# A change to a kernel

A Trainium2 kernel in raw Bass. Each change is traced through the code before it is run; then its result is given, and at the end why.

## The inputs

From the reference program:

~~~python
D_MODEL = 1024
BATCH = 1
SEQ = 256
DEPTH = 2
D_MIX = D_MODEL
SSD_WIDTH = D_MIX // 2
SSD_HEAD_DIM = 64
SSD_HEADS = SSD_WIDTH // SSD_HEAD_DIM
SSD_GROUPS = 2
SSD_STATE = 64
SSD_CONV = 4
SSD_CONV_DIM = SSD_WIDTH + 2 * SSD_GROUPS * SSD_STATE
SSD_CHUNK = 128
DT_MIN = 0.001
DT_MAX = 0.1
HGRN_WIDTH = D_MIX // 4
HGRN_HEAD_DIM = 64
HGRN_HEADS = HGRN_WIDTH // HGRN_HEAD_DIM
HGRN_CHUNK = 16
GATE_FLOOR = 1e-30
RET_WIDTH = D_MIX // 4
RET_HEAD_DIM = 64
RET_HEADS = RET_WIDTH // RET_HEAD_DIM
RET_CHUNK = 128
ROPE_BASE = 10000.0
IN_WIDTHS = (SSD_WIDTH, SSD_CONV_DIM, SSD_HEADS,
             HGRN_WIDTH, HGRN_WIDTH, HGRN_WIDTH, HGRN_WIDTH,
             RET_WIDTH, RET_WIDTH, RET_WIDTH, RET_WIDTH)
D_IN = SSD_WIDTH + SSD_CONV_DIM + SSD_HEADS + 4 * HGRN_WIDTH + 4 * RET_WIDTH
N_GROUPS = 4
EXPERTS_PER_GROUP = 8
N_EXPERTS = N_GROUPS * EXPERTS_PER_GROUP
TOP_K = 2
D_EXPERT = D_MODEL // 4
ADA_SCALE = 0.5
EPS = 1e-6
N_MIXERS = 2
N_A = (DEPTH + 1) // 2
def setup_inputs(seed=0):
    out = dict(first_inputs(seed))
    for name, value in second_inputs(seed + 1).items():
        if name != "x":
            out[name + "_2"] = value
    return out
def setup_inputs(seed=0):
    import zlib
    import numpy as np
    out = dict(_drawn_inputs(seed))
    spreads = {}
    factors = {'norm_ffn_g': 2.729,
     'conv_b': 3.522,
     'ssd_norm_g': 4.012,
     'hgrn_lower_bounds': 6.0,
     'hgrn_norm_g': 6.261,
     'b_grp': 5.473,
     'b_exp': 3.978,
     'ffn_conv_b_2': 6.947,
     'rg_conv_b_2': 4.184,
     'rg_ba_2': 51.11,
     'rg_bx_2': 21.554,
     'gla_b_alpha_2': 8.0}
    for name, (base, spread) in spreads.items():
        noise = np.random.default_rng([zlib.crc32(name.encode()), seed]).standard_normal(out[name].shape)
        drawn = base * np.exp(spread * noise) if base else spread * noise
        out[name] = jnp.asarray(drawn.astype(out[name].dtype))
    for name, factor in factors.items():
        out[name] = (out[name] * factor).astype(out[name].dtype)
    return out
~~~

## The kernel

This version passes the check below. Parts that the changes do not touch are left out, as marked.

~~~python
from contextlib import ExitStack, nullcontext
import numpy as np
import concourse.bass as bass
from concourse import mybir
F32 = mybir.dt.float32
U32 = mybir.dt.uint32
ALU = mybir.AluOpType
ACT = mybir.ActivationFunctionType
AX = mybir.AxisListType
P = 128
D = 1024
T = 256
KT = D // P
# ... lines 14 to 24 left out
RG_BLOCKS, RG_CONV, RG_C = 4, 4, 8.0
GLA_HEADS, GLA_DK, GLA_DV, GLA_RANK, GLA_TAU = 4, 128, 256, 16, 16.0
D_FF = ((8 * D // 3 + 127) // 128) * 128
FT = D_FF // P
# ... lines 29 to 53 left out
OFFSET, _at = {}, 0
for _name, _width in COLS.items():
    OFFSET[_name] = _at
# ... lines 57 to 62 stand in the diff
IN_WIDTHS = {"hf": 256, "hq": 256, "bc": 256, "dt": SSD_HEADS, "rq": 256, "xs0": 256, "rk": 256, "xs1": 256, "tok": 512,
             "hg": 256, "rg": 256, "z0": 256, "z1": 256}
CONV_AT = {"bc": 4, "xs0": 0, "xs1": 2}
# ... lines 66 to 82 left out
class Signal:
    def __init__(self, sem, places):
        self.sem, self.n, self.places = sem, 0, places
    def tick(self, *events):
        self.n += 1
        return self.mark(*events)
    def mark(self, *events):
        for event in events:
            self.places[event] = (self.sem, self.n)
# ... lines 92 to 95 left out
    def then_inc(self, sem, n):
        return self
    def wait_ge(self, sem, n):
        return self
# ... lines 100 to 112 left out
def weight_order():
    out = [("ada", 0, i) for i in range(4)]
    for l in range(DEPTH):
# ... lines 116 to 121 left out
        beside = {("in", l, "tok"): 4, ("in", l, "rg"): 5, ("in", l, "z1"): 6, ("out", l, 1): 7, ("gate_up", l, 0, 0): 8,
                  ("gate_up", l, 0, 1): 9, ("gate_up", l, 0, 2): 10, ("gate_up", l, 0, 3): 11}
        for key in main:
            if key in beside:
                out.append(("ada", l, beside[key]))
            elif key in [("gate_up", l, max(p, 1), 1) for p in MOE_ADA]:
                i = MOE_ADA.index(key[2] if key[2] > 1 else 0)
                out.append(("ada", 1, i) if l == 0 else ("ada_2", 0, i))
            out.append(key)
    out += [("rg_in", 0, 2), ("ada_2", 0, 4), ("rg_in", 0, 3), ("rg_gates", 0, 0), ("ada_2", 0, 5), ("rg_in", 0, 0), ("ada_2", 0, 6)]
    out += [("rg_in", 0, 1), ("ada_2", 0, 7), ("rg_out", 0, 0), ("ada_2", 0, 8), ("rg_out", 0, 1), ("ada_2", 0, 9)]
    later = [("ada_2", 0, 10), ("ada_2", 0, 11)] + [("ada_2", 1, i) for i in range(12)]
    for c in range(FT // 2):
        out += later[c - 3:c - 2] * (c >= 3) + [("ffn_up", 0, c)]
    for m in range(KT):
        out += later[8 + m:9 + m] + [("ffn_down", 0, m)]
    out += [("gla_in", 0, i) for i in (1, 0, 2, 3, 4, 5)] + [("gla_out", 0, 0), ("gla_out", 0, 1)]
# ... lines 139 to 141 left out
    def __init__(self, tensor, size, at=0):
        self.tensor, self.size, self.at = tensor, size, at
    def take(self, *shape):
        n = int(np.prod(shape))
        ap = self.tensor[:, self.at:self.at + n]
        self.at += n
        assert self.at <= self.size, self.at
        if len(shape) == 2:
            return ap.rearrange("p (a b) -> p a b", b=shape[1])
        if len(shape) == 3:
            return ap.rearrange("p (a b c) -> p a b c", b=shape[1], c=shape[2])
        return ap
class MixerSpace:
    def __init__(self, a, beside):
        take = a.take
        self.conv, self.o, self.mixed = take(6, T), take(4, T), take(4, T)
        self.silu_z, self.sig_hg, self.silu_rg = take(4, T), take(2, T), take(2, T)
        self.v_tok, self.xs_tok = take(2, 512), take(2, 512)
# ... lines 160 to 165 left out
        self.cols8, self.sq = take(4, 8), take(4, T)
        self.ra, self.rb = self.silu_z[:, 0:2, :], self.silu_z[:, 2:4, :]
        self.rs = beside[:, 0:4 * TRI].rearrange("p (n t) -> p n t", n=4)
        self.expo = beside[:, 0:4 * T].rearrange("p (n t) -> p n t", n=2)
        self.both = beside[:, 4 * T:8 * T].rearrange("p (n t) -> p n t", n=2)
class MoeSpace:
    def __init__(self, a):
        take = a.take
# ... lines 174 to 192 left out
        a.at = mark
# ... lines 194 to 196 left out
class RgSpace:
    def __init__(self, a):
        take = a.take
        self.xc, self.gate = take(KT, T), take(KT, T)
        self.r, self.i, self.decay, self.mult = take(KT, T), take(KT, T), take(KT, T), take(KT, T)
class GlaSpace:
    def __init__(self, a):
        take = a.take
        self.q, self.k, self.cum = take(4, T), take(4, T), take(4, T)
        self.v_tok, self.silu_r = take(2, D), take(KT, T)
        self.z, self.lgt, self.ones_row = take(T), take(4, T), take(T)
# ... lines 208 to 213 stand in the diff
class Levels:
    halves = LEVELS + [P]
    def __init__(self, tag, space, q, k, cum, heads, nt):
        self.tag, self.q, self.k, self.cum, self.heads, self.nt = tag, q, k, cum, heads, nt
        self.scores, self.expo, self.both = space.scores, space.expo, space.both
# ... lines 219 to 230 left out
        half = self.halves[n]
# ... lines 232 to 237 left out
def two_stacks_kernel(nc, weights, table, x_in, out):
    with ExitStack() as ctx:
# ... lines 240 to 243 left out
        RING_UNITS, ADA_UNITS = 8, 2
        ARENA = 17408
# ... lines 246 to 259 left out
        banks = [ctx.enter_context(nc.psum_tensor(f"bank{i}", [P, 512], F32)) for i in range(8)]
# ... lines 261 to 264 left out
        PE = Signal(sem("s_tensor"), places)
        V = Signal(sem("s_vector"), places)
        S = Signal(sem("s_scalar"), places)
# ... lines 268 to 274 left out
        def at(*event):
            if counting[0]:
                return places.get(event, (s_out, 1))
            return places[event]
# ... lines 279 to 282 left out
        owner, unit, offset, beside, counts = [None] * RING_UNITS, 0, 0, [None] * ADA_UNITS, [0, 0]
        for key in order:
# ... lines 285 to 307 left out
        def piece(key, nk):
            start, n, _ = where[number[key]]
            return ring[:, start:start + n].rearrange("p (k n) -> p k n", k=nk)
        def col(name, i=0, n=1, parts=P):
            o = OFFSET[name] + i
            return tab[0:parts, o:o + n]
        mix = MixerSpace(Arena(arena, ARENA), squares_flat)
        mo = MoeSpace(Arena(arena, ARENA))
        rg = RgSpace(Arena(arena, ARENA))
        gl = GlaSpace(Arena(arena, ARENA))
        ff = FfnSpace(Arena(arena, ARENA))
        hg_levels = [Levels(("hg", l), mix, mix.hq, mix.hk, mix.cum_f, [(n // 2, 64 * (n % 2), 64) for n in range(4)], 2)
                     for l in range(DEPTH)]
        gla_levels = Levels(("gla",), gl, gl.q, gl.k, gl.cum, [(n, 0, P) for n in range(4)], 4)
        ident, ones = col("ident", 0, P), col("ones", 0, P)
        mean_all, mean_256, mean_head = col("mean_all", 0, P), col("mean_256", 0, P), col("mean_head", 0, P)
        dt_u, dt_e, dt, cum = [mix.dts[:, n, :] for n in range(4)]
# ... lines 325 to 328 left out
        def pairs(bank):
            return bank.rearrange("p (a t) -> p a t", t=T)
# ... lines 331 to 338 left out
        ROT = {"mix": (0, 1), "rg": (0, 1, 2, 3), "gla": (0, 1, 2, 3), "ffn": (0, 1, 3, 5, 6, 7)}
        STAGES = [("mix", 0), ("moe", 0), ("mix", 1), ("moe", 1), ("rg", 0), ("ffn", 0), ("gla", 1), ("ffn", 1)]
        NORM_OF = {("mix", 0): 0, ("moe", 0): 1, ("mix", 1): 2, ("moe", 1): 3, ("rg", 0): 5, ("ffn", 0): 7,
# ... lines 342 to 347 left out
        def tensor_program(pe):
            def feature_bank(w, m0, ncols, rhs, nk, bank, *events, norm=None):
                tiles = -(-ncols // P)
                for m in range(m0, min(m0 + 2, tiles)):
                    width = min(P, ncols - m * P)
                    for k in range(nk):
                        if norm is not None and m == m0:
                            pe.wait_ge(*at("h", norm, k))
                        ins = pe.matmul(bank[0:width, (m - m0) * T:(m - m0 + 1) * T], w[:, k, m * P:m * P + width],
                                        rhs[:, k, :], start=(k == 0), stop=(k == nk - 1))
                ins.then_inc(*PE.tick(*events))
            def token_bank(w, b, bank, *events):
                for k in range(KT):
                    ins = pe.matmul(bank[:, :], h[:, k, b * P:(b + 1) * P], w[:, k, :], start=(k == 0),
                                    stop=(k == KT - 1))
                ins.then_inc(*PE.tick(*events))
# ... lines 364 to 368 left out
            def ada_sum(j, bank, banks_used=1):
                acc = ada_acc[:, 512 * (j % 2):512 * (j % 2) + 512]
                pe.wait_ge(*at("ada_scaled", j))
                if j >= banks_used:
                    pe.wait_ge(*at("ada", j - banks_used))
                for m in range(4):
                    ins = pe.matmul(bank[:, m:m + 1], acc[:, m * P:(m + 1) * P], col("one"), start=True, stop=True)
                ins.then_inc(*ADA_SUM.tick(("ada_sum", j)))
# ... lines 377 to 379 left out
            def weighted_values(bank, rows, cols, v, g384, *events):
                pe.matmul(bank[rows, cols:cols + T], v[0], g384[:, 0:T], start=True, stop=False)
                pe.matmul(bank[rows, cols + P:cols + T], v[1], g384[:, T:TRI], start=False,
                          stop=True).then_inc(*PE.tick(*events))
# ... lines 384 to 398 left out
            def in_halves(l):
                for n, u in enumerate(UNITS):
                    tokens = u in ("tok0", "tok1")
                    key = ("in", l, "tok" if tokens else u)
                    w = piece(key, KT)
                    bank = mix_bank(u)
                    pe.wait_ge(*landed(*key))
                    if n >= 2:
                        pe.wait_ge(*at("in_free", l, UNITS[n - 2]))
                    parts, width = (1, IN_WIDTHS[u]) if u == "dt" else (2, P)
                    for part in range(parts):
                        for k in range(4 * part, 4 * part + 4) if tokens else range(KT):
                            if tokens:
                                b = int(u[-1])
                                ins = pe.matmul(bank[:, :], h[:, k, b * P:(b + 1) * P], w[:, k, :], start=(k == 0),
                                                stop=(k == KT - 1))
                            else:
                                if n == 0 and part == 0:
                                    pe.wait_ge(*at("h", NORM_OF["mix", l], k))
                                ins = pe.matmul(bank[0:width, part * T:(part + 1) * T], w[:, k, part * P:part * P + width],
                                                h[:, k, :], start=(k == 0), stop=(k == KT - 1))
                        if part == parts - 1:
                            ins.then_inc(*PE.tick(("in", l, u), *[("used", *key)] * (u != "tok0")))
                        yield
# ... lines 423 to 609 left out
            def gathered_experts(l):
# ... lines 611 to 710 left out
                def down(p):
# ... lines 712 to 717 left out
                    for f in range(2):
                        for c in range(2):
                            for j in range(2):
# ... lines 721 to 723 left out
                                if f == 1 and c == 1:
                                    ins.then_inc(*DOWN.tick(("used", "down", l, 2 * p + j), ("down", l, p)))
# ... lines 726 to 734 left out
                def scatter(i, groups):
                    for j in range(2):
                        m = 2 * i + j
                        for n in groups:
                            ins = pe.matmul(moe_out(m), mo.y_group[n][:, m * P:(m + 1) * P],
                                            mo.pick_t[:, n, :], start=(n == 0 and j == 0), stop=(n == N_GROUPS - 1),
                                            skip_group_check=True)
# ... lines 742 to 780 left out
            def dense_experts(l):
# ... lines 782 to 795 left out
                for e in range(N_EXPERTS + 1):
                    if e < N_EXPERTS:
# ... lines 798 to 802 left out
                        for base, bank in ((0, banks[0]), (FE, banks[1])):
                            for m in range(2):
                                for k in range(KT):
# ... lines 806 to 810 left out
                                    if base and m == 1 and k % 2 == 1 and k < KT - 1 and e % 2 == 1:
                                        ins.then_inc(*GATE_UP.tick(("used", *key)))
# ... lines 813 to 816 left out
                            else:
                                ins.then_inc(*GATE_UP.tick(("used", *key), ("d_up", l, e)))
                    if e > 0:
# ... lines 820 to 829 left out
                        ins.then_inc(*DOWN.tick(("d_down", l, j), ("used", *key)))
                    if e % 2 == 0 and e // 2 - 1 in MOE_ADA:
                        ada_sum(12 * (l + 1) + MOE_ADA.index(e // 2 - 1), banks[2])
            def moe(l):
                settle_stage(("moe", l))
                for k in range(KT):
                    pe.wait_ge(*at("h", NORM_OF["moe", l], k))
# ... lines 837 to 872 left out
                PE.n = n0 + top
                PE.mark(("experts", l))
                norm = NORM_OF["moe", l] + 1
# ... lines 876 to 888 stand in the diff
                            g = 2 * c + half - 1
                            mean_square(norm, (2 * g, 2 * g + 1), banks[4])
                mean_square(norm, (6, 7), banks[4])
            def rglru():
                settle_stage(("rg", 0))
                u = 0
                for c in range(2):
                    key = ("rg_in", 0, 2 + c)
                    pe.wait_ge(*landed(*key))
                    for half in range(2):
# ... lines 899 to 933 stand in the diff
                settle_stage(("gla", 1))
                w_z = col("gla_w_z", 0, KT * GLA_RANK).rearrange("p (k n) -> p k n", k=KT)
                for k in range(KT):
                    pe.wait_ge(*at("h", NORM_OF["gla", 1], k))
# ... lines 938 to 940 left out
                pe.wait_ge(*at("gla_z_copy"))
                for m in range(4):
                    ins = pe.matmul(banks[5 + m // 2][:, (m % 2) * T:(m % 2 + 1) * T],
# ... lines 944 to 969 stand in the diff
                        pe.wait_ge(*at("level_factors", lv.tag, n))
# ... lines 971 to 992 stand in the diff
                settle_stage(("ffn", l))
                n = NORM_OF["ffn", l]
                ids = ROT["ffn"]
                u = 0
                for c in range(FT // 2):
                    key = ("ffn_up", l, c)
                    pe.wait_ge(*landed(*key))
                    for half in range(2):
                        if u >= 6:
                            pe.wait_ge(*at("ffn_free", l, u - 6))
                        feature_bank(piece(key, KT), 2 * half, 512, h, KT, banks[ids[u % 6]], ("ffn_up", l, u),
                                     *[("used", *key)] * half, norm=None if u else n)
# ... lines 1005 to 1016 stand in the diff
                    if l == 0 and m < 7 and m % 2 == 0:
                        ada_sum(44 + m // 2, banks[2])
# ... lines 1019 to 1036 left out
        def vector_program(vec):
            def prev():
                if V.n:
                    vec.wait_ge(*V.now())
            def tt(o, a, b, op, *events):
                prev()
                vec.tensor_tensor(o, a, b, op).then_inc(*V.tick(*events))
# ... lines 1044 to 1049 left out
            def stt(o, a, s, b, op0, op1, *events):
                prev()
                vec.scalar_tensor_tensor(out=o, in0=a, scalar=s, in1=b, op0=op0, op1=op1).then_inc(*V.tick(*events))
# ... lines 1053 to 1055 left out
            def copy(o, a, *events):
                prev()
                vec.tensor_copy(o, a).then_inc(*V.tick(*events))
# ... lines 1059 to 1067 left out
            def settle_stage(stage):
                for e in ("p", "s", "g"):
                    vec.wait_ge(*at("end", e, *before(stage)))
            def ada_scale(j, ks=range(KT)):
                name, l, i = ADA_KEYS[j]
                acc = ada_acc[:, 512 * (j % 2):512 * (j % 2) + 512]
                c_at = 8 if name == "ada_2" else 0
                if j == 0:
                    vec.wait_ge(*at("c_act"))
                if j >= 2:
                    vec.wait_ge(*at("ada_sum", j - 2))
                for k in ks:
                    key = (name, l, i, k // 4)
                    w = piece(key, 4)[:, k % 4, :]
                    if k % 4 == 0 or k == ks[0]:
                        vec.wait_ge(*landed(*key))
                    events = [("used", *key)] * (k % 4 == 3) + [("ada_scaled", j)] * (k == KT - 1)
                    if k == 0:
                        vec.tensor_scalar(acc, w, c_act[:, c_at:c_at + 1], None, ALU.mult).then_inc(*ADA.tick())
                        continue
                    vec.wait_ge(*ADA.now())
                    vec.scalar_tensor_tensor(out=acc, in0=w, scalar=c_act[:, c_at + k:c_at + k + 1], in1=acc,
                                             op0=ALU.mult, op1=ALU.add).then_inc(*ADA.tick(*events))
            def ada_bias(j, bank):
                name, l, i = ADA_KEYS[j]
                bias = col("b_ada" if name == "ada" else "b_ada_2", 48 * l + 4 * i, 4)
                vec.wait_ge(*at("ada_sum", j))
                vec.tensor_tensor(mods[:, 4 * j:4 * j + 4], bank[:, 0:4], bias, ALU.add).then_inc(*ADA.tick(("ada", j)))
# ... lines 1096 to 1109 left out
            def level_exponents(lv, n):
                half = lv.halves[n]
                cv, _, _, ev, _ = lv.views(n)
                mid = cv[:, :, half - 1:half].broadcast_to([P, lv.nt * T // (2 * half), half])
                if n >= 2:
                    vec.wait_ge(*at("level_exp", lv.tag, n - 2))
                tt(ev[:, :, 0:half], mid, cv[:, :, 0:half], ALU.subtract)
                tt(ev[:, :, half:], cv[:, :, half:], mid, ALU.subtract, ("level_diff", lv.tag, n))
            def level_factors(lv, n):
                half = lv.halves[n]
                _, qv, kv, ev, bv = lv.views(n)
                vec.wait_ge(*at("level_exp", lv.tag, n))
# ... lines 1122 to 1126 left out
            def level_place(lv, n, pair):
# ... lines 1128 to 1133 left out
                for g, members, blocks in lv.of(n):
                    vec.wait_ge(*at("level", lv.tag, n, g))
                    m0, step, count = members[0], members[1] - members[0], len(members)
                    for at_, b in enumerate(blocks):
                        cols = P if n == 7 else b * T
                        dst = lv.scores[:, m0:m0 + step * (count - 1) + 1:step, cols:cols + P]
# ... lines 1140 to 1142 left out
                        if n == 7:
                            copy(dst, data, *events)
                        else:
                            vec.wait_ge(*at("level_zero", lv.tag))
# ... lines 1147 to 1157 stand in the diff
                level_place(lv, 7, pair)
            def mixer(l):
                settle_stage(("mix", l))
# ... lines 1161 to 1164 left out
                def bias(i):
# ... lines 1166 to 1300 left out
                norm = NORM_OF["mix", l] + 1
# ... lines 1302 to 1417 left out
            def moe(l):
# ... lines 1419 to 1486 left out
                norm = NORM_OF["moe", l] + 1
# ... lines 1488 to 1491 left out
            def square_y(n, y, m, count, ready):
                vec.wait_ge(*at(*ready))
# ... lines 1494 to 1503 left out
            def rglru():
# ... lines 1505 to 1512 left out
                ts(sp[:, 8:16], sp[:, 8:16], RG_C, None, ALU.mult, None, ("rg_sp",))
                for u in range(4):
# ... lines 1515 to 1535 stand in the diff
                    tt(rg.xc[:, tiles, :], rg.gate[:, tiles, :], rg.r[:, tiles, :], ALU.mult, ("rg_gated", g))
                ada_bias(31, banks[6])
                ada_scale(32)
# ... lines 1539 to 1546 left out
            def gla():
# ... lines 1548 to 1554 left out
                stt(gl.ab[:, :, :], gl.lgt[:, :, :], -1.0, gl.lgt[:, :, :], ALU.mult, ALU.max, ("gla_abs",))
                vec.wait_ge(*at("gla_log"))
                stt(gl.lgt[:, :, :], gl.lgt[:, :, :], 0.0, gl.ab[:, :, :], ALU.min, ALU.subtract)
# ... lines 1558 to 1576 stand in the diff
                    square_y(n, y, 2 * g, 2, ("proj_copy", "gla", g))
                gated_residual(n, mod(3), y, col("norm_g_2", 5 * 8, 8), 16, 47)
                V.mark(("end", "v", "gla", 1))
            def conv_ffn(l):
                settle_stage(("ffn", l))
                ids = ROT["ffn"]
# ... lines 1583 to 1647 left out
        def scalar_program(sc):
            def prev():
                if S.n:
                    sc.wait_ge(*S.now())
            def act(o, a, func, *events, scale=1.0, bias=None):
                b = bias if bias is not None else 0.0
                if bias is None and func != ACT.Copy:
                    b = col("zero", parts=a.shape[0])
                prev()
                sc.activation(o, a, func, bias=b, scale=scale).then_inc(*S.tick(*events))
            def copy(o, a, *events):
                prev()
                sc.activation(o, a, ACT.Copy, bias=0.0, scale=1.0).then_inc(*S.tick(*events))
            def settle_stage(stage):
                for e in ("p", "v", "g"):
                    sc.wait_ge(*at("end", e, *before(stage)))
            def logs():
                sc.preload_act_table_set("natural_log_exp_and_others")
# ... lines 1666 to 1675 left out
            def square_x(n, k, count, ready):
                if ready is not None:
                    sc.wait_ge(*at(*ready))
# ... lines 1679 to 1685 left out
            def level_exp(lv):
                for n in range(8):
                    sc.wait_ge(*at("level_diff", lv.tag, n))
                    act(lv.expo[:, n % 2, :], lv.expo[:, n % 2, :], ACT.Exp, ("level_exp", lv.tag, n))
                    yield
            def mixer(l):
# ... lines 1692 to 1694 left out
                exps = level_exp(lv)
# ... lines 1696 to 1713 left out
                def decay(n):
# ... lines 1715 to 1719 left out
                    act(dec[:, T:TRI], banks[3][:, P:T], ACT.Relu, ("spread_read", l, n), scale=-1.0,
                        bias=mix.cols8[:, 1, n:n + 1])
# ... lines 1722 to 1786 left out
                norm = NORM_OF["mix", l] + 1
# ... lines 1788 to 1846 left out
            def moe(l):
# ... lines 1848 to 1861 left out
                with sc.If(flag > 0):
                    dense_experts(l)
                    sc.wait_ge(*S.now())
                    sc.sem_inc(S.sem, n0 + S_ARM - S.n)
                S.n = n0
                with sc.Else():
                    gathered_experts(l)
                    sc.wait_ge(*S.now())
                    sc.sem_inc(S.sem, n0 + S_ARM - S.n)
                S.n = n0 + S_ARM
                norm = NORM_OF["moe", l] + 1
# ... lines 1873 to 1876 left out
            def project_out(stage, y):
                logs()
                for g in range(4):
                    sc.wait_ge(*at("proj", stage, g))
                    copy(y[:, 2 * g:2 * g + 2, :], pairs(banks[g][:, :]), ("proj_copy", stage, g))
# ... lines 1882 to 1885 left out
            def rglru():
# ... lines 1887 to 1890 left out
                act(sp[:, 0:8], sp[:, 0:8], ACT.Ln, ("lam_log",), bias=col("one"))
                sc.preload_act_table(ACT.Sigmoid)
                for u in range(4):
# ... lines 1894 to 1904 stand in the diff
                for m in range(KT):
                    act(rg.decay[:, m, :], rg.r[:, m, :], ACT.Exp, scale=sp[:, m:m + 1])
                    act(rg.mult[:, m, :], rg.r[:, m, :], ACT.Tanh, ("rg_tanh",), scale=sp[:, 8 + m:9 + m])
# ... lines 1908 to 1920 left out
            def gla():
                settle_stage(("gla", 1))
                sc.wait_ge(*at("gla_abs"))
# ... lines 1924 to 1965 stand in the diff
            def conv_ffn(l):
                settle_stage(("ffn", l))
                sc.preload_act_table(ACT.Gelu_apprx_tanh)
                ids = ROT["ffn"]
                for c in range(FT // 2):
                    buf = ff.tmp[:, c % 2, :, :]
                    if c >= 2:
                        sc.wait_ge(*at("ffn_act", l, c - 2))
# ... lines 1974 to 1984 left out
                for m in range(KT):
                    sc.wait_ge(*at("ffn_down", l, m))
# ... lines 1987 to 2024 left out
        def gpsimd_program(pool):
            def prev():
                if G.n:
                    pool.wait_ge(*G.now())
            def tt(o, a, b, op, *events):
                prev()
                pool.tensor_tensor(o, a, b, op).then_inc(*G.tick(*events))
            def zero_scores(lv, *after):
                for event in after:
                    pool.wait_ge(*at(*event))
# ... lines 2035 to 2056 left out
        def sync_program(sp):
            first = OFFSET[FIRST_LATER]
            sp.dma_start(tab[:, 0:first], table[:, 0:first]).then_inc(s_table, 16)
            for k, ((start, n, off), key) in enumerate(zip(where, order)):
# ... lines 2061 to 2064 left out
                for former in reuse[k]:
                    sp.wait_ge(*at("used", *former))
# ... lines 2067 to 2081 left out
        def _(eng):
            sync_program(eng)
        @block.tensor
        def _(eng):
            tensor_program(eng)
        @block.vector
        def _(eng):
            vector_program(eng)
        @block.scalar
        def _(eng):
            scalar_program(eng)
        @block.gpsimd
        def _(eng):
# ... lines 2095 to 2112 left out
    half = HEAD // 2
# ... lines 2114 to 2154 left out
    z, xbc, dt, hq, hf, hi, hg, rq, rk, rv, rg = [np.arange(off[n], off[n + 1]) for n in range(11)]
# ... lines 2156 to 2159 left out
    def piece(name, l, n, c=0):
# ... lines 2161 to 2199 left out
    for key in order:
# ... lines 2201 to 2207 left out
~~~

## The check

Each version is built for the chip and then run in the instruction-level simulator with its race detector on. The run must end, and the outputs must be finite and agree with the reference within bounds. A version can fail by a data race, a semaphore race, a deadlock, NaN or inf, wrong values, a read of memory that it has not written, or a refusal by the build. The simulator fills memory that was never written with NaN and refuses most reads of bytes that still belong to an earlier tile.

## Change 1, to the kernel above

~~~diff
--- before.py
+++ after.py
@@ -57,6 +57,8 @@
     _at += _width
 N_COLS = _at
 UNIT = 2048
+GLA_UNITS = (1, 1, 0, 0, 2, 2, 3, 3, 4, 4, 5, 5)
+GLA_BANKS = (0, 1, 2, 3, 0, 1, 2, 3, 6, 7, 0, 1)
 ADA_NAMES = ("ada", "ada_2")
 MOE_ADA = (0, 4, 8, 12)
 UNITS = ["hf", "hq", "bc", "dt", "rq", "xs0", "rk", "xs1", "tok0", "tok1", "hg", "rg", "z0", "z1"]
@@ -208,6 +210,8 @@
         self.ab = take(4, T)
         self.scores, self.expo, self.both = take(4, TRI), take(2, 4 * T), take(2, 4 * T)
         self.sq = self.v_tok.rearrange("p a b -> p (a b)").rearrange("p (a b) -> p a b", b=T)
+        self.rs = self.ab
+        self.o = self.both.rearrange("p n t -> p (n t)").rearrange("p (a t) -> p a t", t=T)
 class FfnSpace:
     def __init__(self, a):
         self.y, self.act, self.tmp = a.take(KT, T), a.take(FT, T), a.take(2, 4, T)
@@ -876,13 +880,22 @@
                 pe.wait_ge(*at("ada", 12 * (l + 1) + 3))
                 mean_square(norm, range(KT), banks[2])
                 PE.mark(("end", "p", "moe", l))
-            def project_out(stage, name, src, norm, ada_after=()):
+            def project_out(stage, name, src, norm, ready, ada_after=()):
                 for c in range(2):
                     key = (name, 0, c)
                     pe.wait_ge(*landed(*key))
                     for half in range(2):
-                        feature_bank(piece(key, KT), 2 * half, 512, src, KT, banks[2 * c + half],
-                                     ("proj", stage, 2 * c + half), *[("used", *key)] * half)
+                        if c or half:
+                            feature_bank(piece(key, KT), 2 * half, 512, src, KT, banks[2 * c + half],
+                                         ("proj", stage, 2 * c + half), *[("used", *key)] * half)
+                        else:
+                            w = piece(key, KT)
+                            for k in range(KT):
+                                pe.wait_ge(*at(ready, k // 2))
+                                for m in range(2):
+                                    ins = pe.matmul(banks[0][:, m * T:(m + 1) * T], w[:, k, m * P:(m + 1) * P], src[:, k, :],
+                                                    start=(k == 0 and m == 0), stop=(k == KT - 1), skip_group_check=True)
+                            ins.then_inc(*PE.tick(("proj", stage, 0)))
                         if 2 * c + half in ada_after:
                             ada_sum(ada_after[2 * c + half], banks[5 + half], 2)
                         if c or half:
@@ -899,35 +912,33 @@
                         feature_bank(piece(key, KT), 2 * half, 512, h, KT, banks[u], ("rg_x", u),
                                      *[("used", *key)] * half, norm=None if u else NORM_OF["rg", 0])
                         u += 1
-                ada_sum(28, banks[5], 2)
                 key = ("rg_gates", 0, 0)
                 start, n, _ = where[number[key]]
                 gv = ring[:, start:start + n].rearrange("p (w b k n) -> p w b k n", w=2, b=RG_BLOCKS, k=2)
                 pe.wait_ge(*landed(*key))
-                pe.wait_ge(*at("rg_conv", 3))
-                for which in range(2):
-                    for b in range(RG_BLOCKS):
-                        i = 4 * which + b
-                        if which:
-                            pe.wait_ge(*at("rg_gate", b))
+                for b in range(RG_BLOCKS):
+                    pe.wait_ge(*at("rg_conv", b))
+                    for which in range(2):
+                        if which and b >= 2:
+                            pe.wait_ge(*at("rg_gate", b + 2))
+                        bank = banks[(4, 7)[b % 2] if which else b]
                         for m in range(2):
                             for k in range(2):
-                                ins = pe.matmul(banks[b][:, m * T:(m + 1) * T], gv[:, which, b, k, m * P:(m + 1) * P],
+                                ins = pe.matmul(bank[:, m * T:(m + 1) * T], gv[:, which, b, k, m * P:(m + 1) * P],
                                                 rg.xc[:, 2 * b + k, :], start=(k == 0), stop=(k == 1))
-                        ins.then_inc(*PE.tick(("rg_gates", i), ("used", *key)))
-                    ada_sum(29 + which, banks[6 - which], 2)
+                        ins.then_inc(*PE.tick(("rg_gates", 4 * which + b), ("used", *key)))
                 for c in range(2):
                     key = ("rg_in", 0, c)
                     pe.wait_ge(*landed(*key))
                     for half in range(2):
                         g = 2 * c + half
-                        pe.wait_ge(*at("rg_gate", 4 + g))
+                        pe.wait_ge(*at("rg_gate", g))
                         feature_bank(piece(key, KT), 2 * half, 512, h, KT, banks[g], ("rg_y", g),
                                      *[("used", *key)] * half)
-                        if g == 0:
-                            ada_sum(31, banks[6], 2)
-                pe.wait_ge(*at("rg_gated", 3))
-                project_out("rg", "rg_out", rg.xc, NORM_OF["rg", 0] + 1, {2: 32, 3: 33})
+                        ada_sum(28 + g, banks[5 + g % 2], 2)
+                for g in range(4):
+                    pe.wait_ge(*at("rg_gate", 4 + g))
+                project_out("rg", "rg_out", rg.xc, NORM_OF["rg", 0] + 1, "rg_gated", {2: 32, 3: 33})
                 mean_square(NORM_OF["rg", 0] + 2, range(KT), banks[7])
                 PE.mark(("end", "p", "rg", 0))
             def gla():
@@ -944,26 +955,31 @@
                                     tab[0:GLA_RANK, OFFSET["gla_w_alpha"] + m * P:OFFSET["gla_w_alpha"] + (m + 1) * P],
                                     gl.z[0:GLA_RANK, :], start=True, stop=True)
                 ins.then_inc(*PE.tick(("gla_alpha",)))
-                def in_banks():
-                    u = 0
-                    for i in (1, 0, 2, 3, 4, 5):
-                        key = ("gla_in", 0, i)
+                def in_halves():
+                    for u, i in enumerate(GLA_UNITS):
+                        if u < 0:
+                            continue
+                        key, half = ("gla_in", 0, i), u % 2
+                        w, bank = piece(key, KT), banks[GLA_BANKS[u]]
                         pe.wait_ge(*landed(*key))
-                        for half in range(2):
-                            if u >= 4:
-                                pe.wait_ge(*at("gla_free", u - 4))
-                            used = [("used", *key)] * half
-                            if i in (2, 3):
-                                token_bank(piece(key, KT), half, banks[u % 4], ("gla_in", u), *used)
-                            else:
-                                feature_bank(piece(key, KT), 2 * half, 512, h, KT, banks[u % 4], ("gla_in", u), *used)
-                            u += 1
+                        if u >= 4:
+                            pe.wait_ge(*at("gla_free", u - 4))
+                        for part in range(2):
+                            m = 2 * half + part
+                            for k in range(4 * part, 4 * part + 4) if i in (2, 3) else range(KT):
+                                if i in (2, 3):
+                                    ins = pe.matmul(bank[:, :], h[:, k, half * P:(half + 1) * P], w[:, k, :], start=(k == 0),
+                                                    stop=(k == KT - 1))
+                                else:
+                                    ins = pe.matmul(bank[:, part * T:(part + 1) * T], w[:, k, m * P:(m + 1) * P], h[:, k, :],
+                                                    start=(k == 0), stop=(k == KT - 1))
+                            if part == 1:
+                                ins.then_inc(*PE.tick(("gla_in", u), *[("used", *key)] * half))
                             yield
-                beside = in_banks()
-                for _ in range(4):
+                beside = in_halves()
+                for _ in range(2 * (4 - 0)):
                     next(beside)
                 pe.wait_ge(*at("gla_free", 3))
-                pe.wait_ge(*at("gla_lgt"))
                 lv = gla_levels
                 for n in range(-1, 8):
                     if n >= 0:
@@ -971,22 +987,29 @@
                     level_products(lv, n, (6, 7))
                     if n >= 0:
                         next(beside)
-                pe.wait_ge(*at("gla_free", 11))
+                next(beside)
+                next(beside)
                 pe.wait_ge(*at("gla_scored"))
+                for n in range(GLA_HEADS):
+                    pe.wait_ge(*at("gla_free", 4 + n))
                 for n in range(GLA_HEADS):
                     for j in range(2):
                         m = 2 * n + j
-                        weighted_values(banks[m // 2], slice(0, P), j * T,
+                        weighted_values(banks[n], slice(0, P), j * T,
                                         [gl.v_tok[:, b, m * P:(m + 1) * P] for b in range(2)], gl.scores[:, n, :],
                                         ("gla_out", m))
-                pe.wait_ge(*at("gla_sq"))
-                for m in range(GLA_HEADS):
+                next(beside)
+                next(beside)
+                for n in range(GLA_HEADS):
+                    pe.wait_ge(*at("gla_sq", n))
                     for j in range(2):
-                        ins = pe.matmul(banks[4 + m // 2][:, (m % 2) * T:(m % 2 + 1) * T], mean_256,
-                                        gl.sq[:, 2 * m + j, :], start=(j == 0), stop=(j == 1))
-                ins.then_inc(*PE.tick(("gla_ms",)))
-                pe.wait_ge(*at("gla_normed"))
-                project_out("gla", "gla_out", h, NORM_OF["gla", 1] + 1)
+                        ins = pe.matmul(banks[4 + n // 2][:, (n % 2) * T:(n % 2 + 1) * T], mean_256, gl.sq[:, 2 * n + j, :],
+                                        start=(j == 0), stop=(j == 1))
+                    if n % 2 == 1:
+                        ins.then_inc(*PE.tick(("gla_ms", n // 2)))
+                for _ in beside:
+                    pass
+                project_out("gla", "gla_out", gl.o, NORM_OF["gla", 1] + 1, "gla_normed")
                 mean_square(NORM_OF["gla", 1] + 2, range(KT), banks[7])
                 PE.mark(("end", "p", "gla", 1))
             def conv_ffn(l):
@@ -1005,12 +1028,17 @@
                         u += 1
                     if l == 0 and c > 0:
                         ada_sum(33 + c, banks[2])
-                pe.wait_ge(*at("ffn_act", l, FT // 2 - 1))
+                pe.wait_ge(*at("ffn_act", l, FT // 2 - 2))
                 for m in range(KT):
                     key = ("ffn_down", l, m)
                     pe.wait_ge(*landed(*key))
                     pe.wait_ge(*at("ffn_free", l, u - 6))
-                    feature_bank(piece(key, FT), 0, P, ff.act, FT, banks[ids[u % 6]], ("ffn_down", l, m), ("used", *key))
+                    w, bank = piece(key, FT), banks[ids[u % 6]]
+                    for k in range(FT):
+                        if m == 0 and k == FT - 2:
+                            pe.wait_ge(*at("ffn_act", l, FT // 2 - 1))
+                        ins = pe.matmul(bank[:, 0:T], w[:, k, :], ff.act[:, k, :], start=(k == 0), stop=(k == FT - 1))
+                    ins.then_inc(*PE.tick(("ffn_down", l, m), ("used", *key)))
                     u += 1
                     if m:
                         mean_square(n + 1, (m - 1,), banks[4])
@@ -1147,11 +1175,14 @@
                             prev()
                             vec.copy_predicated(dst, mask.unsqueeze(1).broadcast_to([P, count, P]), data).then_inc(
                                 *V.tick(*events))
-            def leveled_scores(lv, pair):
+            def leveled_scores(lv, pair, *factors):
                 level_exponents(lv, 0)
                 for n in range(8):
                     if n < 7:
                         level_exponents(lv, n + 1)
+                    if n == 0:
+                        for event in factors:
+                            vec.wait_ge(*at(*event))
                     level_factors(lv, n)
                     level_place(lv, n - 1, pair)
                     yield
@@ -1515,21 +1546,22 @@
                     conv_taps(pairs(banks[u]), [rg.xc[:, 2 * u + j, :] for j in range(2)],
                               lambda j, tap: col("rg_conv_w", tap * KT + 2 * u + j), RG_CONV, ("rg_first", u),
                               ("rg_conv", u))
-                    if u < 2:
-                        ada_scale(28 + u)
-                ada_scale(30)
-                ada_scale(31)
-                for j in range(28, 31):
-                    ada_bias(j, banks[5 + j % 2])
+                ada_scale(28)
+                ada_scale(29)
                 vec.wait_ge(*at("rg_tanh"))
                 tt(rg.i[:, :, :], rg.i[:, :, :], rg.xc[:, :, :], ALU.mult)
                 ts(rg.r[:, :, :], rg.mult[:, :, :], 2.0, TANH_FLOOR, ALU.mult, ALU.max, ("rg_floor",))
+                ada_bias(28, banks[5])
+                ada_scale(30)
+                ada_bias(29, banks[6])
                 vec.wait_ge(*at("rg_logs"))
                 tt(rg.mult[:, :, :], rg.r[:, :, :], rg.mult[:, :, :], ALU.subtract, ("rg_diff",))
                 vec.wait_ge(*at("rg_mult"))
                 tt(rg.i[:, :, :], rg.i[:, :, :], rg.mult[:, :, :], ALU.mult)
                 for m in range(KT):
                     scan(rg.r[:, m, :], rg.decay[:, m, :], rg.i[:, m, :])
+                ada_scale(31)
+                ada_bias(30, banks[5])
                 for g in range(4):
                     tiles = slice(2 * g, 2 * g + 2)
                     vec.wait_ge(*at("rg_gelu", g))
@@ -1558,19 +1590,20 @@
                 ts(gl.lgt[:, :, :], gl.lgt[:, :, :], 1.0 / GLA_TAU, None, ALU.mult, None)
                 for m in range(4):
                     scan(gl.cum[:, m, :], gl.ones_row, gl.lgt[:, m, :])
-                vec.wait_ge(*at("gla_free", 3))
-                for _ in leveled_scores(gla_levels, (6, 7)):
+                for _ in leveled_scores(gla_levels, (6, 7), ("gla_free", 3)):
                     pass
                 V.mark(("gla_scored",))
-                vec.wait_ge(*at("gla_copied"))
-                tt(gl.sq[:, :, :], h[:, :, :], h[:, :, :], ALU.mult, ("gla_sq",))
-                tt(h[:, :, :], h[:, :, :], gl.silu_r[:, :, :], ALU.mult)
-                vec.wait_ge(*at("gla_rstd"))
                 for n in range(GLA_HEADS):
-                    for j in range(2):
-                        m = 2 * n + j
-                        stt(h[:, m, :], h[:, m, :], col("gla_norm_g", j), gl.sq[:, n, :], ALU.mult, ALU.mult,
-                            ("gla_normed",))
+                    two = slice(2 * n, 2 * n + 2)
+                    vec.wait_ge(*at("gla_copied", n))
+                    tt(gl.sq[:, two, :], gl.o[:, two, :], gl.o[:, two, :], ALU.mult, ("gla_sq", n))
+                for n in range(GLA_HEADS):
+                    two = slice(2 * n, 2 * n + 2)
+                    vec.wait_ge(*at("gla_rstd", n // 2))
+                    for m in (2 * n, 2 * n + 1):
+                        stt(gl.o[:, m, :], gl.o[:, m, :], col("gla_norm_g", m % 2), gl.rs[:, n, :], ALU.mult, ALU.mult)
+                    vec.wait_ge(*at("gla_gate", n))
+                    tt(gl.o[:, two, :], gl.o[:, two, :], gl.silu_r[:, two, :], ALU.mult, ("gla_normed", n))
                 n = NORM_OF["gla", 1] + 1
                 y = arena[:, 0:KT * T].rearrange("p (k t) -> p k t", t=T)
                 for g in range(4):
@@ -1894,11 +1927,12 @@
                     conv_first(pairs(banks[u]), [rg.xc[:, 2 * u + j, :] for j in range(2)],
                                lambda j: col("rg_conv_w", (RG_CONV - 1) * KT + 2 * u + j),
                                lambda j: col("rg_conv_b", 2 * u + j), ("rg_x", u), ("rg_first", u))
-                for which, (dst, bias) in enumerate(((rg.r, "rg_ba"), (rg.i, "rg_bx"))):
-                    for b in range(RG_BLOCKS):
+                for b in range(RG_BLOCKS):
+                    for which, (dst, bias) in enumerate(((rg.r, "rg_ba"), (rg.i, "rg_bx"))):
+                        bank = banks[(4, 7)[b % 2] if which else b]
                         sc.wait_ge(*at("rg_gates", 4 * which + b))
                         for m in range(2):
-                            act(dst[:, 2 * b + m, :], banks[b][:, m * T:(m + 1) * T], ACT.Sigmoid,
+                            act(dst[:, 2 * b + m, :], bank[:, m * T:(m + 1) * T], ACT.Sigmoid,
                                 *[("rg_gate", 4 * which + b)] * m, bias=col(bias, 2 * b + m))
                 sc.preload_act_table(ACT.Tanh)
                 sc.wait_ge(*at("rg_sp"))
@@ -1924,42 +1958,49 @@
                 act(gl.ab[:, :, :], gl.ab[:, :, :], ACT.Exp, scale=-1.0)
                 act(gl.ab[:, :, :], gl.ab[:, :, :], ACT.Ln, ("gla_log",), bias=col("one"))
                 def evacuations():
-                    u = 0
-                    for i in (1, 0, 2, 3, 4, 5):
-                        for half in range(2):
-                            sc.wait_ge(*at("gla_in", u))
-                            bank, free = banks[u % 4], ("gla_free", u)
-                            if i == 1:
-                                copy(gl.k[:, 2 * half:2 * half + 2, :], pairs(bank[:, :]), free)
-                            elif i == 0:
-                                prev()
-                                sc.activation(gl.q[:, 2 * half:2 * half + 2, :], pairs(bank[:, :]), ACT.Copy, bias=0.0,
-                                              scale=GLA_DK ** -0.5).then_inc(*S.tick(free))
-                            elif i in (2, 3):
-                                copy(gl.v_tok[:, half, 512 * (i - 2):512 * (i - 1)], bank[:, :], free)
-                            else:
-                                m = 4 * (i - 4) + 2 * half
-                                copy(gl.silu_r[:, m:m + 2, :], pairs(bank[:, :]), free)
-                            u += 1
-                            yield
+                    for u, i in enumerate(GLA_UNITS[:8]):
+                        half = u % 2
+                        sc.wait_ge(*at("gla_in", u))
+                        bank, free = banks[GLA_BANKS[u]], ("gla_free", u)
+                        if i == 1:
+                            copy(gl.k[:, 2 * half:2 * half + 2, :], pairs(bank[:, :]), free)
+                        elif i == 0:
+                            prev()
+                            sc.activation(gl.q[:, 2 * half:2 * half + 2, :], pairs(bank[:, :]), ACT.Copy, bias=0.0,
+                                          scale=GLA_DK ** -0.5).then_inc(*S.tick(free))
+                        else:
+                            copy(gl.v_tok[:, half, 512 * (i - 2):512 * (i - 1)], bank[:, :], free)
+                        yield
+                def output_gate(u):
+                    sc.wait_ge(*at("gla_in", u))
+                    m = 2 * (u - 8)
+                    act(gl.silu_r[:, m:m + 2, :], pairs(banks[GLA_BANKS[u]][:, :]), ACT.Silu, ("gla_free", u), ("gla_gate", u - 8))
                 beside = evacuations()
+                exps = level_exp(gla_levels)
                 for _ in range(4):
                     next(beside)
-                exps = level_exp(gla_levels)
                 next(exps)
-                for n in range(8):
-                    if n < 7:
-                        next(exps)
-                    next(beside)
-                act(gl.silu_r[:, :, :], gl.silu_r[:, :, :], ACT.Silu)
-                logs()
+                next(exps)
+                for n in range(1, 7):
+                    next(exps)
+                    if n % 2:
+                        next(beside)
+                for _ in beside:
+                    pass
+                sc.preload_act_table(ACT.Silu)
                 for n in range(GLA_HEADS):
                     sc.wait_ge(*at("gla_out", 2 * n + 1))
-                    copy(h[:, 2 * n:2 * n + 2, :], pairs(banks[n][:, :]), ("gla_copied",))
-                sc.wait_ge(*at("gla_ms"))
-                for n in (0, 2):
-                    act(gl.sq[:, n:n + 2, :], pairs(banks[4 + n // 2][:, :]), ACT.Ln, bias=col("eps"))
-                act(gl.sq[:, 0:4, :], gl.sq[:, 0:4, :], ACT.Exp, ("gla_rstd",), scale=-0.5)
+                    copy(gl.o[:, 2 * n:2 * n + 2, :], pairs(banks[n][:, :]), ("gla_copied", n))
+                output_gate(8)
+                output_gate(9)
+                logs()
+                for i in range(2):
+                    sc.wait_ge(*at("gla_ms", i))
+                    act(gl.rs[:, 2 * i:2 * i + 2, :], pairs(banks[4 + i][:, :]), ACT.Ln, bias=col("eps"))
+                    act(gl.rs[:, 2 * i:2 * i + 2, :], gl.rs[:, 2 * i:2 * i + 2, :], ACT.Exp, ("gla_rstd", i), scale=-0.5)
+                sc.preload_act_table(ACT.Silu)
+                output_gate(10)
+                output_gate(11)
                 project_out("gla", arena[:, 0:KT * T].rearrange("p (k t) -> p k t", t=T))
                 residual_squares(NORM_OF["gla", 1] + 1)
                 S.mark(("end", "s", "gla", 1))
~~~

### Trace

1. The hunks, in order.
- Constants `GLA_UNITS` and `GLA_BANKS` are new.
- `GlaSpace` gains `rs` over `ab` and `o` over `both`; `sq` stays over `v_tok`.
- `project_out` (tensor) takes `ready`; its first half goes k-outer into `banks[0]`.
- `rglru` (tensor): gates go block by block, in banks b and 4/7; `ada_sum` 28 to 31 move.
- `gla` (tensor): `in_halves` replaces `in_banks`; unit 8 goes to bank 6, 9 to 7, 10 and 11 to 0 and 1; `gla_sq`, `gla_ms` and `gla_normed` are split by head or pair.
- `conv_ffn` (tensor): the last `ffn_act` wait moves inside m=0.
- `leveled_scores`: the `gla_free 3` wait moves to before factor 0.
- `rglru` (vector): ada work is reordered.
- `gla` (vector): squares and norms go per head on `gl.o`.
- `rglru` (scalar): the gate order is swapped.
- `gla` (scalar): evacuations cover 8 units; `output_gate` is new; copies go to `gl.o`.

2. Space in `GlaSpace`: q, k, cum 3072; v_tok 2048 and silu_r 2048 give 7168; z, lgt, ones 1536 give 8704; ab 1024 gives 9728; scores 1536 gives 11264; expo and both 4096 give 15360 of 17408. The new names allocate nothing. `o` is 2×1024 = 2048 floats = 8×256, and `rs` is 4×256. The shapes fit.

3. `project_out`, bank 0: k=0, m=0 has start=True and m=1 has start=False. Is m=1 accumulated onto stale data? The Trainium skill's PSUM page says first_mm clears the written bits of the whole 2 KiB bank on the written quadrants. Columns 256..511 are then clear, so m=1, k=0 overwrites, and k=1..7 adds in both halves. Values hold. Source tile k waits `at(ready, k // 2)`: k=0,1 on 0, k=6,7 on 3, matching `("rg_gated", g)` and `("gla_normed", n)`.

4. `rglru` gates. b=0 uses banks 0 and 4; b=1 uses 1 and 7; b=2 uses 2 and 4, after `rg_gate 4`; b=3 uses 3 and 7, after `rg_gate 5`. Bank b waits `rg_conv b`, which follows `rg_first`. The scalar loop has the same b-major order and bank expression. `rg_y g` waits `rg_gate g`, the sigmoid that empties bank g. Banks 4 and 7 are released by the four waits on `rg_gate 4+g` before projection. Bank 0's gelu read lies behind `rg_gated 0`. Nothing open on these lines.

5. Ada cycle? Vector runs scale 28 and 29, bias 28, scale 30, bias 29, then after the scans scale 31 and bias 30. PE sums 28 after `rg_y 0`, 29 after 1, 30 after 2, 31 after 3. Scale 30 needs sum 28, which needs `rg_gate 0` and `rg_in 0`; in `weight_order`, `rg_in 0` stands ahead of that ada piece. Sum 30 needs scale 30 and bias 28, both earlier than the `rg_logs` wait. Scale 31 needs sum 29. Sum 31 needs scale 31 and bias 29. Banks 5, 6, 5, 6 agree with `ada_bias`. No cycle appears.

6. `in_halves` counts: 12 units × 2 parts = 24 yields. The first 8 cover units 0..3; the level loop's n=0..7 covers 4..7; two more give unit 8; two give unit 9; the final loop gives 10 and 11. Scalar evacuations: 4, then n=1,3,5 give 3, and the drain gives unit 7. Eight in all.

7. Unit 8 writes bank 6 before `pe.wait_ge(*at("gla_scored"))`. Are level products in bank 6 already read? The unit waits only `gla_free 4`, a scalar copy. Vector's order is factors 7, place 6, place 7, both places with the pair (6, 7). The lines choosing the bank within the pair, and the waits inside `level_products`, are left out, so this remains a suspicion. It would be a bank 6 conflict if the last placements read that bank.

8. Units 10 and 11 reuse banks 0 and 1, which hold heads 0 and 1. PE has by then waited `gla_sq n` for all n, and each follows `gla_copied n`, so both banks are read out. Bank 7 for unit 9 comes after `gla_scored`.

9. The per-head squares. `gl.sq` is `self.v_tok.rearrange(...)`, a flat view of 2048 floats. Trip n=0: `tt(gl.sq[:, two, :], ...)` with `two` = 0:2 writes floats 0..511, which are `v_tok[:, 0, 0:512]`, the values for m=0..3, heads 0 and 1. Who still reads them? PE's head 1 takes `gl.v_tok[:, b, m * P:(m + 1) * P]` with m=2,3: floats 256..511 for b=0.

10. Which wait orders the write behind that read? Vector waits `("gla_copied", 0)`. Scalar's copy for n=0 waits `("gla_out", 1)`, the tick after m=1. PE issues m=2 and m=3 after that tick with no wait on scalar or vector in between. Vector's own `prev()` adds only vector's history, and `gla_scored` precedes all outputs. So nothing puts `gla_out 2` or `3` before the write. Trip n=1 writes floats 512..1023, m=4..7 of block 0, after only `gla_out 3`; heads 2 and 3 still read them. Trips n=2 and 3 write block 1 (1024..2047): n=2 covers m=0..3, already done; it follows `gla_out 5`. n=3 covers m=4..7, after `gla_out 7`, safe.

11. Did the former code close it? The single name `("gla_copied",)` was marked by all four copies, so its place was the last, behind `gla_out 7`. Splitting the name by head removed that cover. The overlap is unordered on any schedule, even where PE happens to be early.

12. Remaining places. `gl.o` over `both`: the first copy follows `gla_out 1`, issued after PE's level products and `gla_scored`. `rs` over `ab`: Ln writes follow `gla_ms`, long after vector's `lgt` subtraction. `y` covers q and k, disjoint from `gl.o`. `output_gate 8..11` carries gates 0..3 for `silu_r` tiles 2g, 2g+1, each waited. In ffn, m=0 waits the last `ffn_act` at k = FT-2, the first of the last pair.

13. Weighing: the square writing over `v_tok` while later heads' value matmuls read it is unordered by the printed lines. The bank 6 suspicion, if real, is the same kind. Values would often come out right, but the race detector is on, so the forecast is a data race in the gla stage.

Verdict before the run: it fails with a data race (chance of passing: 4 in 100).

### Result

The version failed with a data race.

~~~text
PsumBankConflict: PSUM bank conflict (core 0): DVE READ(bank6) and the earlier PE WRITE(bank6) both use PSUM bank 6, partitions 0-31, and nothing orders them: the earlier instruction is PE instruction #3284 and engine DVE is only synchronized with PE instructions through #3274.
Prior Instruction I-9145 :  PE Matmult out=[dt.float32@bank6_set:[[512, 128], [1, 256]]] in=[dt.float32@normed_set+1280:[[2048, 128], [1, 256]], dt.float32@weight_ring_set+2560:[[20480, 128], [1, 128]]] start_tensor_calc=False stop_tensor_calc=False tile_size=(128, 128) tile_position=(0, 0) 
Current Instruction I-14083 : DVE TensorCopy wait:S[s_vector]>=1055 out=[dt.float32@arena_set+9856:[[17408, 128], [384, 4], [1, 128]]] in=[dt.float32@bank6_set:[[512, 128], [1, 512]]]  update:S[s_vector]++1
  F
~~~

## Trying a fix

Step 7's suspicion holds: PE #3284 is unit 8's k=5 product into bank 6; DVE, synchronized through #3274, still reads level 7. A repair must wait on `gla_scored` first. Also mended: steps 9 and 10's `gl.sq`, and unit 10, whose bank 0 `project_out` overwrites after `gla_normed` 0.

~~~diff
--- before.py
+++ after.py
@@ -59,5 +59,5 @@
 UNIT = 2048
 GLA_UNITS = (1, 1, 0, 0, 2, 2, 3, 3, 4, 4, 5, 5)
-GLA_BANKS = (0, 1, 2, 3, 0, 1, 2, 3, 6, 7, 0, 1)
+GLA_BANKS = (0, 1, 2, 3, 0, 1, 2, 3, 6, 7, 2, 1)
 ADA_NAMES = ("ada", "ada_2")
 MOE_ADA = (0, 4, 8, 12)
@@ -210,5 +210,5 @@
         self.ab = take(4, T)
         self.scores, self.expo, self.both = take(4, TRI), take(2, 4 * T), take(2, 4 * T)
-        self.sq = self.v_tok.rearrange("p a b -> p (a b)").rearrange("p (a b) -> p a b", b=T)
+        self.sq = self.expo.rearrange("p n t -> p (n t)").rearrange("p (a t) -> p a t", t=T)
         self.rs = self.ab
         self.o = self.both.rearrange("p n t -> p (n t)").rearrange("p (a t) -> p a t", t=T)
@@ -988,7 +988,7 @@
                     if n >= 0:
                         next(beside)
+                pe.wait_ge(*at("gla_scored"))
                 next(beside)
                 next(beside)
-                pe.wait_ge(*at("gla_scored"))
                 for n in range(GLA_HEADS):
                     pe.wait_ge(*at("gla_free", 4 + n))
~~~

Unit 8 now follows the last placement, which needs only level products already issued, so no cycle forms. `expo` holds the 2048 floats of `sq` and its last readers precede the squares. Unit 10 takes bank 2 after head 2's copy, and projection reaches bank 2 only after `gla_normed` 2 and 3. The arena total is unchanged. Left-out lines, especially in `level_products` and the projection tail, remain the risk; passing is likely. Chance of passing: 87 in 100.

The patched version passed the check.

The pass bears out the bank 6 cause, since of the three edits only the moved wait touches unit 8 or bank 6. The three edits pass together; none was tested alone, and the patched version was not run on a chip. It cures the fault but gives up unit 8's overlap with the last placements. By the printed lines, bank 4 for unit 8, with a `gla_free` 8 wait before the mean square, is another place; it was not tried. So "must wait on `gla_scored` first" is too strict. Vector also passes "level_zero", so "only level products" is false; no cycle follows.

## Why change 1 failed

The Trainium skill's PSUM page gives the rule: a TensorE write and a VectorE read must not meet in one bank and quadrant. Formerly units 8 to 11 went to `banks[u % 4]`, banks 0 to 3, away from the scores. On a chip the fault would show if the two overlap: status 1004 and mostly wrong data in the read; unit 8 can also overwrite scores not yet copied.

The trace in hindsight. The outcome was reached mainly by another cause. Step 7 named the reported conflict but left it a suspicion, because the lines choosing the bank are left out; the result settles it.

Step 7's "The unit waits only `gla_free 4`" is false: it also waits `landed(*key)`.

Steps 9 to 11 are a second race by the code, which no run showed: head 0's squares overwrite `v_tok` while head 1 may still read it. The patched version puts `sq` over `expo`.

Steps 8 and 12 missed a third, shown by no run either: `project_out` writes bank 0 for k=0..3 behind `gla_normed` 0 and 1 only, unordered with `output_gate(10)` reading bank 0. In the patched version unit 10 is in bank 2.

To carry over. When projection work is interleaved into a stage and given a PSUM bank that another engine still reads, check that the first matmul, and not only a later one, is ordered after that engine's last access, by a direct wait or through another engine.
